# A change to a kernel

A Trainium2 kernel in Tile. Each change is traced through the code before it is run; then its result is given, and at the end why.

## The inputs

From the reference program:

~~~python
D_MODEL = 1024
BATCH = 1
SEQ = 128
DEPTH = 1
DEC_BATCH = 1
DEC_SEQ = 1024
PAST_LEN = 128
GRID_W = 64
N_ATT_HEADS = 8
DIFF_HEAD_DIM = 64
V_HEAD_DIM = 2 * DIFF_HEAD_DIM
QK_WIDTH = N_ATT_HEADS * 2 * DIFF_HEAD_DIM
D_ATT = N_ATT_HEADS * V_HEAD_DIM
D_LRU = 1024
N_LRU_BLOCKS = 8
LRU_BLOCK = D_LRU // N_LRU_BLOCKS
CONV_WIDTH = 4
LRU_C = 8.0
D_MIX = D_ATT + D_LRU
SPLITS = (QK_WIDTH, 2 * QK_WIDTH, 2 * QK_WIDTH + D_ATT, 2 * QK_WIDTH + 2 * D_ATT, 2 * QK_WIDTH + 2 * D_ATT + D_LRU)
D_IN_TOTAL = 2 * QK_WIDTH + 2 * D_ATT + 2 * D_LRU
ROPE_BASE = 10000.0
Q_BLOCK = 128
EPS = 1e-6
kernel_name = "hybrid_diffattn_rglru_prefix_step"
_drawn_inputs = setup_inputs
def setup_inputs(seed: int = 0) -> dict:
    key = jax.random.key(seed)
    ks = jax.random.split(key, 32)
    f32 = jnp.float32
    nrm = lambda k, s, sc: jax.random.normal(k, s, f32) * sc
    a0 = jax.random.uniform(ks[20], (DEPTH, 2, D_LRU), f32, 0.9, 0.999)
    s0 = a0 ** (1.0 / LRU_C)
    return {
        "x_prompt": nrm(ks[0], (BATCH, SEQ, D_MODEL), 1.0),
        "x_sample": nrm(ks[1], (DEC_BATCH, DEC_SEQ, D_MODEL), 1.0),
        "cache_k": nrm(ks[2], (DEC_BATCH, DEPTH, PAST_LEN, N_ATT_HEADS, 2 * DIFF_HEAD_DIM), 1.0),
        "cache_v": nrm(ks[3], (DEC_BATCH, DEPTH, PAST_LEN, N_ATT_HEADS, V_HEAD_DIM), 1.0),
        "state_lru": nrm(ks[4], (DEC_BATCH, DEPTH, 2, D_LRU), 0.5),
        "c": nrm(ks[5], (DEC_BATCH, D_MODEL), 1.0),
        "c_ctx": nrm(ks[6], (D_MODEL,), 1.0),
        "w_ada": nrm(ks[7], (DEPTH, D_MODEL, 3 * D_MODEL), 0.5 * D_MODEL ** -0.5),
        "b_ada": nrm(ks[8], (DEPTH, 3 * D_MODEL), 0.02),
        "g_pre": 1.0 + nrm(ks[9], (DEPTH, D_MODEL), 0.02),
        "w_in": nrm(ks[10], (DEPTH, D_MODEL, D_IN_TOTAL), D_MODEL ** -0.5),
        "lambda_q1": nrm(ks[11], (DEPTH, DIFF_HEAD_DIM), 0.1),
        "lambda_k1": nrm(ks[12], (DEPTH, DIFF_HEAD_DIM), 0.1),
        "lambda_q2": nrm(ks[13], (DEPTH, DIFF_HEAD_DIM), 0.1),
        "lambda_k2": nrm(ks[14], (DEPTH, DIFF_HEAD_DIM), 0.1),
        "g_subln": 1.0 + nrm(ks[15], (DEPTH, V_HEAD_DIM), 0.02),
        "conv_w": nrm(ks[16], (DEPTH, CONV_WIDTH, D_LRU), CONV_WIDTH ** -0.5),
        "conv_b": nrm(ks[17], (DEPTH, D_LRU), 0.02),
        "w_rgate": nrm(ks[18], (DEPTH, 2, N_LRU_BLOCKS, LRU_BLOCK, LRU_BLOCK), LRU_BLOCK ** -0.5),
        "b_rgate": nrm(ks[19], (DEPTH, 2, D_LRU), 0.02),
        "w_igate": nrm(ks[21], (DEPTH, 2, N_LRU_BLOCKS, LRU_BLOCK, LRU_BLOCK), LRU_BLOCK ** -0.5),
        "b_igate": nrm(ks[22], (DEPTH, 2, D_LRU), 0.02),
        "lru_lambda": jnp.log(s0) - jnp.log1p(-s0),
        "w_out": nrm(ks[23], (DEPTH, D_MIX, D_MODEL), D_MIX ** -0.5),
        "g_post": 1.0 + nrm(ks[24], (DEPTH, D_MODEL), 0.02),
    }
def setup_inputs(seed=0):
    import zlib
    import numpy as np
    out = dict(_drawn_inputs(seed))
    spreads = {}
    factors = {'cache_k': 8.0,
     'cache_v': 8.0,
     'state_lru': 3.653,
     'g_pre': 2.991,
     'lambda_q1': 3.533,
     'lambda_k1': 8.0,
     'lambda_q2': 8.0,
     'lambda_k2': 8.0,
     'g_subln': 26.343,
     'b_rgate': 8.0,
     'b_igate': 7.495,
     'g_post': 22.65}
    for name, (base, spread) in spreads.items():
        noise = np.random.default_rng([zlib.crc32(name.encode()), seed]).standard_normal(out[name].shape)
        drawn = base * np.exp(spread * noise) if base else spread * noise
        out[name] = __import__('jax').numpy.asarray(drawn.astype(out[name].dtype))
    for name, factor in factors.items():
        out[name] = (out[name] * factor).astype(out[name].dtype)
    return out
~~~

## The kernel

This version passes the check below. Parts that the changes do not touch are left out, as marked.

~~~python
from contextlib import ExitStack
import numpy as np
import concourse.bass as bass
import concourse.tile as tile
from concourse import mybir
from concourse._compat import with_exitstack
from concourse.masks import make_identity
F32 = mybir.dt.float32
F32R = mybir.dt.float32r
F16 = mybir.dt.float16
I32 = mybir.dt.int32
AF = mybir.ActivationFunctionType
# ... lines 13 to 16 left out
P = 128
D = 1024
KT = D // P
NH = 8
HD = 64
CTX = 128
LAT = 1024
T = CTX + LAT
CH = 384
NCH = T // CH
KEYS = CTX + LAT
NT = T // P
UW = 1158
UC = UW // 3
ULAT = 130
EPS = 1e-6
# ... lines 33 to 40 stand in the diff
    ("b_ada", 24), ("g_pre", 8), ("conv_w", 32), ("conv_b", 8), ("b_rgate", 16),
    ("b_igate", 16), ("lru_lambda", 16), ("state_lru", 16), ("g_subln", 1), ("cond", 16),
]
VEC_OFF = {}
_o = 0
for _n, _w in VEC_LAYOUT:
    VEC_OFF[_n] = (_o, _o + _w)
    _o += _w
NVEC = _o
@with_exitstack
def hybrid_step_kernel(ctx: ExitStack, tc: tile.TileContext, io):
    nc = tc.nc
    V, S, G, PE = nc.vector, nc.scalar, nc.gpsimd, nc.tensor
    const = ctx.enter_context(tc.tile_pool(name="const", bufs=1))
    dr = ctx.enter_context(tc.tile_pool(name="dr", bufs=1, space=DRAM))
    def f(ap):
        return ap.bitcast(F32)
    def move(out, in_):
        nc.sync.dma_start(out=f(out), in_=f(in_))
    def split_lo(eng, lo, val, hi):
        eng.tensor_tensor(out=lo, in0=val, in1=f(hi), op=ALU.subtract)
    def mm3(out, lh, ll, rh, rl, start, stop):
        PE.matmul(out, lhsT=lh, rhs=rh, start=start, stop=False)
        PE.matmul(out, lhsT=lh, rhs=rl, start=False, stop=False)
        PE.matmul(out, lhsT=ll, rhs=rh, start=False, stop=stop)
    qs = [dr.tile([P, 3, T], F32R, name=f"qs{h}") for h in range(NH)]
    ks = dr.tile([P, 2, NH, T + CTX], F32R, name="ks")
    vs = [dr.tile([P, 2, 2, 10, P], F16, name=f"vs{i}") for i in range(NH // 2)]
    sgs = [dr.tile([P, T], F32, name=f"sgs{h}") for h in range(NH)]
    mixg = [dr.tile([P, len(g), 2, T], F32R, name=f"mix{i}") for i, g in enumerate(GROUPS)]
    mix = {kt: mixg[i][:, j] for i, g in enumerate(GROUPS) for j, kt in enumerate(g)}
    gate_d = dr.tile([2, D], F32, name="gate_d")
    ctx.enter_context(tc.manual_schedule())
    vec = const.tile([P, NVEC], F32, name="vec")
    nc.sync.dma_start(out=vec, in_=io["vecs"])
# ... lines 76 to 78 left out
    ident = const.tile([P, P], F32, name="ident")
    onesf = const.tile([P, P], F32, name="onesf")
    epsc = const.tile([P, 1], F32, name="epsc")
    G.memset(onesf, 1.0)
    G.memset(epsc, EPS)
    make_identity(nc, ident)
    epsh = const.tile([P, NH], F32, name="epsh")
    lam = const.tile([P, 1], F32, name="lam")
    lsig = const.tile([P, 1], F32, name="lsig")
    gsub = const.tile([P, 1], F32, name="gsub")
# ... lines 89 to 96 left out
    def newton(k, x, y, t):
        yi = y.bitcast(I32)
        if k == 1:
            V.tensor_scalar(out=yi, in0=x.bitcast(I32), scalar1=1, scalar2=None, op0=ALU.logical_shift_right)
        elif k == 2:
            V.tensor_scalar(out=yi, in0=yi, scalar1=-1, scalar2=0x5F3759DF, op0=ALU.mult, op1=ALU.add)
        elif k == 3:
            V.tensor_scalar(out=x, in0=x, scalar1=-0.5, scalar2=None, op0=ALU.mult)
        elif k % 3 == 1:
            V.tensor_tensor(out=t, in0=y, in1=y, op=ALU.mult)
        elif k % 3 == 2:
            V.tensor_tensor(out=t, in0=t, in1=x, op=ALU.mult)
# ... lines 109 to 121 stand in the diff
        move(out=kts[h][:, mp], in_=ks[:, mp, h])
    def load_v(h):
        vts[h] = kp.tile([P, 2, 10, P], F16, tag="vt", name=f"vt{h}")
        nc.sync.dma_start(out=vts[h], in_=vs[h // 2][:, h % 2])
    def load_q(n):
        h, i = tiles[n]
        qts[h, i] = kp.tile([P, 3, P], F32R, tag="qt", name=f"qt{h}_{i}", bufs=5)
        move(out=qts[h, i], in_=qs[h][:, :, i * P:(i + 1) * P])
    with ExitStack() as pa:
        psa = pa.enter_context(tc.tile_pool(name="psa", bufs=1, space=PSUM))
        def big(name):
            return psa.tile([P, 3, 512], F32, tag="big", name=name)
        def small(name):
            return psa.tile([P, 512], F32, tag="small", name=name, bufs=5)
        hp = pa.enter_context(tc.tile_pool(name="hp", bufs=1))
        hTh = [hp.tile([P, T], F32R, name=f"hTh{k}") for k in range(KT)]
        hTl = [hp.tile([P, T], F32R, name=f"hTl{k}") for k in range(KT)]
        wp = pa.enter_context(tc.tile_pool(name="wp", bufs=2))
# ... lines 140 to 147 left out
        raws, wts = {}, {}
        cnt = {"load": 0, "split": 0, "tick": 0}
        def w_load():
            i = cnt["load"]
            if i < len(order):
                pair, m = order[i]
                raws[i] = wp.tile([P, KT, P], F32, tag="wraw", name=f"wraw{i}", bufs=3)
                nc.sync.dma_start(out=raws[i], in_=io["w_in"][2 * pair + m])
                cnt["load"] += 1
        def w_split():
            i = cnt["split"]
            if i < len(order):
                pair, m = order[i]
                if m == 0:
                    wts[pair] = tuple(wp.tile([P, 2, KT, P], F32R, tag=t, name=f"{t}{pair}") for t in ("whi", "wlo"))
                hi, lo = wts[pair]
                S.copy(out=hi[:, m], in_=raws[i])
                split_lo(G, lo[:, m], raws[i], hi[:, m])
# ... lines 166 to 168 left out
        def after(d, fn):
            later.setdefault(cnt["tick"] + d, []).append(fn)
        def tick():
            cnt["tick"] += 1
            for fn in later.pop(cnt["tick"], []):
                fn()
        def chunk(acc, pair, m, j, k0=0, k1=KT):
            hi, lo = wts[pair]
            c = slice(j * CH, (j + 1) * CH)
            for k in range(k0, k1):
                mm3(acc[:, :CH], hi[:, m, k], lo[:, m, k], hTh[k][:, c], hTl[k][:, c], k == 0, k == KT - 1)
        with ExitStack() as stp:
            sp = stp.enter_context(tc.tile_pool(name="sp", bufs=1))
            sw = stp.enter_context(tc.tile_pool(name="sw", bufs=2))
            wa, modr = {}, {}
            def load_wa(half, part, b0=0, b1=4):
                c = part * D + half * 512
                for b in range(b0, b1):
                    raw = sw.tile([P, 2, 512], F32, tag="wa", name=f"wa{half}{part}{b}", bufs=8)
                    nc.sync.dma_start(out=raw, in_=io["w_ada"][b * 256:(b + 1) * 256, c:c + 512]
                                      .rearrange("(k p) c -> p k c", p=P))
                    wa[half, part, b] = raw
            load_wa(0, 1)
            load_wa(0, 0, 0, 2)
            xt = [sp.tile([P, T], F32, name=f"xt{k}") for k in range(KT)]
            for k in range(KT):
                nc.sync.dma_start(out=xt[k], in_=io["xT"][:, k])
# ... lines 196 to 199 left out
            nc.sync.dma_start(out=lamv, in_=io["lamv"].to_broadcast([P, 4, HD]))
# ... lines 201 to 205 left out
            S.activation(out=cs, in_=cond, func=AF.Sigmoid)
            V.tensor_tensor(out=cs, in0=cs, in1=cond, op=ALU.mult)
            V.tensor_copy(out=csh, in_=cs)
            split_lo(V, csl, cs, csh)
            V.tensor_scalar(out=gsub, in0=vcol("g_subln"), scalar1=LAM_INIT - 1.0, scalar2=None, op0=ALU.mult)
            ba = VEC_OFF["b_ada"][0]
            gp = vcol("g_pre")
            modp = small("modp")
            ssq = small("ssq")
            rb = big("rb")
            modT = sp.tile([P, 16, 2], F32, name="modT")
            qsum = sp.tile([P, T], F32, name="qsum")
            xc = sp.tile([P, NT], F32, name="xc0")
            yc = sp.tile([P, NT], F32, name="yc0")
            tcol = sp.tile([P, NT], F32, name="tc0")
            def mod(half, part, b0=0, b1=4):
                for b in range(b0, b1):
                    raw = wa.pop((half, part, b))
                    for i in range(2):
                        PE.matmul(modp[0:2], lhsT=cs[:, 2 * b + i], rhs=raw[:, i], start=b == 0 and i == 0,
                                  stop=b == 3 and i == 1)
            def mod_rows(half, part):
                rows = modr[half, part] = sw.tile([2, 512], F32, tag="rows", name=f"rows{half}{part}", bufs=1)
# ... lines 229 to 256 left out
            def sqsum(k):
                sq = qsum if k == 0 else sw.tile([P, T], F32, tag="sq", name=f"sq{k}", bufs=2)
# ... lines 259 to 355 left out
        lp = lp_.enter_context(tc.tile_pool(name="lp", bufs=2, reuse_waits="tile"))
# ... lines 357 to 398 left out
        def gate(n, d, kind):
            b = blk[n]
            gwh, gwl = b["gw"]
            ga = big(f"ga{n}_{d}_{kind}")
            for j in range(3):
                c = slice(j * UC, (j + 1) * UC)
                mm3(ga[:, j, :UC], gwh[:, kind + d], gwl[:, kind + d], b["uh"][:, c], b["ul"][:, c], True, True)
            b0 = VEC_OFF["b_igate" if kind else "b_rgate"][0] + 8 * d + n
            gs = lp.tile([P, UW], F32, tag=f"gs{kind}", name=f"gs{n}_{d}_{kind}")
            S.activation(out=gs.rearrange("p (j c) -> p j c", j=3), in_=ga[:, :, :UC], func=AF.Sigmoid,
                         bias=vec[:, b0:b0 + 1])
            b[d, kind] = gs
# ... lines 411 to 441 left out
        def silu(pool, tag, name, accs):
            sg = pool.tile([P, T], F32, tag=tag, name=name)
# ... lines 444 to 450 left out
        def both(n):
            hf, hb = blk[n]["w", 0], blk[n]["w", 1]
            for a, b in ((0, CTX), (ULAT, ULAT + LAT)):
                G.tensor_tensor(out=hf[:, a:b], in0=hf[:, a:b], in1=hb[:, a:b], op=ALU.add)
        def mixed(n):
            sg, hf = blk[n]["sg"], blk[n]["w", 0]
            for a, b, o in ((0, CTX, 0), (CTX, T, ULAT - CTX)):
                V.tensor_tensor(out=sg[:, a:b], in0=sg[:, a:b], in1=hf[:, a + o:b + o], op=ALU.mult)
        def mix_split(n):
            sg = blk[n]["sg"]
# ... lines 461 to 486 left out
        for n in range(NH):
# ... lines 488 to 510 left out
            sg = silu(lp, "sg", f"lsg{n}", gaccs)
# ... lines 512 to 552 left out
        def cached_keys():
# ... lines 554 to 556 left out
            def send():
                for mp in range(2):
                    for part in range(2):
                        r = 64 * (mp ^ part)
                        move(out=ks[r:r + 64, mp, :, T:],
                             in_=cks[part][64 * mp:64 * mp + 64].rearrange("p (h c) -> p h c", h=NH))
# ... lines 563 to 571 left out
        def qk_block(which, h):
# ... lines 573 to 596 left out
            def send():
                hi, lo = d["hl"]
                if which == 0:
                    for m2 in range(2):
                        for r in (slice(0, 64), slice(64, 128)):
                            move(out=qs[h][r, m2], in_=hi[64 * m2:64 * m2 + 64])
                    move(out=qs[h][:, 2], in_=lo)
                else:
                    for mp in range(2):
                        for part, val in enumerate((hi, lo)):
                            r = 64 * (mp ^ part)
                            move(out=ks[r:r + 64, mp, h, 0:T], in_=val[64 * mp:64 * mp + 64])
# ... lines 609 to 611 left out
        def v_block(pr):
# ... lines 613 to 620 left out
            for t in range(NT):
                acc = small(f"v{pr}_{t}")
                a3 = acc[:, :2 * P].rearrange("p (m c) -> p m c", m=2)
                c = slice(t * P, (t + 1) * P)
                for k in range(KT):
                    mm3(a3, hTh[k][:, c], hTl[k][:, c], hi[:, :, k], lo[:, :, k], k == 0, k == KT - 1)
                for m in range(2):
                    S.copy(out=vf[m][:, t], in_=acc[:, m * P:(m + 1) * P])
                vmax(t)
                if t == 0:
                    for m in range(2):
                        nc.sync.dma_start(out=io["o_v"][:, (2 * pr + m) * P:(2 * pr + m + 1) * P], in_=vf[m][:, 0])
# ... lines 633 to 641 left out
            def peak():
                tp = small(f"vmt{pr}")
                PE.transpose(tp[0:2, :P], vm, ident)
# ... lines 645 to 649 left out
                V.tensor_scalar(out=vb, in0=onesf[0:2], scalar1=vr, scalar2=VSC, op0=ALU.mult, op1=ALU.mult)
            def spread():
                tp = small(f"vmu{pr}")
                PE.transpose(tp[:, 0:2], vb, ident[0:2, 0:2])
                V.tensor_copy(out=sgv, in_=tp[:, 0:2])
                V.scalar_tensor_tensor(out=epsh[:, 2 * pr:2 * pr + 2], in0=sgv, scalar=EPS, in1=sgv, op0=ALU.mult,
                                       op1=ALU.mult)
            def halves():
                d["v16"] = []
                for m in range(2):
                    v16 = lp.tile([P, 2, 10, P], F16, tag="gs2", name=f"v16_{pr}_{m}")
                    S.activation(out=v16[:, 0], in_=vf[m], func=AF.Copy, scale=sgv[:, m:m + 1])
                    V.scalar_tensor_tensor(out=v16[:, 1], in0=vf[m], scalar=sgv[:, m:m + 1], in1=v16[:, 0],
                                           op0=ALU.mult, op1=ALU.subtract)
                    d["v16"].append(v16)
            def send():
                for m in range(2):
                    nc.sync.dma_start(out=vs[pr][:, m], in_=d["v16"][m])
# ... lines 668 to 671 left out
            after(4, send)
        grow = {}
        def gate_step(i):
            half, k = divmod(i, KT)
            c = slice(half * 512, (half + 1) * 512)
            if k % 2 == 0:
                grow["raw"] = lp.tile([P, 2, 512], F32, tag="sg", name=f"gwa{i}")
                nc.sync.dma_start(out=grow["raw"], in_=io["w_ada"][k * P:(k + 2) * P, 2 * D + half * 512:2 * D + half * 512 + 512]
                                  .rearrange("(k p) c -> p k c", p=P))
            raw = grow["raw"][:, k % 2]
            def split():
                hi = grow["hi"] = lp.tile([P, 512], F32R, tag="gwh", name=f"gwah{i}", bufs=1)
                lo = grow["lo"] = lp.tile([P, 512], F32R, tag="gwl", name=f"gwal{i}", bufs=1)
                S.copy(out=hi, in_=raw)
                split_lo(V, lo, raw, hi)
            def mult():
                if k == 0:
                    grow["acc"] = small(f"gacc{half}")
                acc = grow["acc"]
                mm3(acc[0:2], csh[:, k], csl[:, k], grow["hi"], grow["lo"], k == 0, k == KT - 1)
                if k == KT - 1:
                    b_ = lp.tile([2, 2, 512], F32, tag="gw", name=f"gb{half}", bufs=1)
                    nc.sync.dma_start(out=b_[:, 0], in_=io["b_gate"][:, c].to_broadcast([2, 512]))
                    nc.sync.dma_start(out=b_[:, 1], in_=io["g_post"][:, c].to_broadcast([2, 512]))
                    V.tensor_tensor(out=b_[:, 0], in0=acc[0:2], in1=b_[:, 0], op=ALU.add)
                    V.tensor_tensor(out=b_[:, 0], in0=b_[:, 0], in1=b_[:, 1], op=ALU.mult)
                    nc.sync.dma_start(out=gate_d[:, c], in_=b_[:, 0])
# ... lines 699 to 702 left out
        for pr in range(NH // 2):
# ... lines 704 to 707 left out
        def g_block(pool, h):
            gaccs = []
            for j in range(NCH):
                acc = small(f"ga{h}_{j}")
                chunk(acc, 12 + h // 2, h % 2, j)
                gaccs.append(acc)
# ... lines 714 to 716 left out
            sg = silu(pool, "sg", f"sg{h}", gaccs)
            silu_mult(sg, gaccs)
            after(1, lambda: nc.sync.dma_start(out=sgs[h], in_=sg))
        g_block(lp, 0)
        for _ in range(3):
            tick()
        lp_.close()
        kp = ctx.enter_context(tc.tile_pool(name="kp", bufs=2, side="right", reuse_waits="tile"))
        gp_ = pa.enter_context(tc.tile_pool(name="gp", bufs=2, reuse_waits="tile"))
        for n in range(2):
            load_k(0, n)
# ... lines 728 to 735 stand in the diff
    with ExitStack() as pb:
        psb = pb.enter_context(tc.tile_pool(name="psb", bufs=2, space=PSUM))
        op = pb.enter_context(tc.tile_pool(name="op", bufs=1, reuse_waits="tile"))
        acc_o = [op.tile([P, D], F32, name=f"acc{t}") for t in range(NT)]
        def big(name):
            return psb.tile([P, 3, 512], F32, tag="big", name=name)
# ... lines 742 to 786 stand in the diff
                return (0, CTX) if i == 0 else (CTX, KEYS)
            def scores(n, mp):
                h, i = tiles[n]
                key0, nk = geom(i)
# ... lines 791 to 797 stand in the diff
                w_ = min(CH, nk)
                sps = big(f"s{n}_{mp}")
                rows = slice(64 * mp, 64 * mp + 64)
                qt, kt_ = qts[h, i], kts[h]
                for j in range(nk // w_):
                    c = slice(key0 + j * w_, key0 + (j + 1) * w_)
                    PE.matmul(sps[:, j, :w_], lhsT=qt[:, mp], rhs=kt_[:, mp, c], start=True, stop=False)
                    PE.matmul(sps[:, j, :w_], lhsT=qt[rows, 2], rhs=kt_[rows, mp, c], start=False, stop=True)
                sv = sps[:, :nk // w_, :w_]
                V.tensor_reduce(out=d["mx"][:, mp:mp + 1], in_=sv, axis=AX.XY, op=ALU.max, negate=True)
                if mp == 0:
                    V.tensor_scalar(out=d["mx"][:, 0:1], in0=d["mx"][:, 0:1], scalar1=lsig, scalar2=None, op0=ALU.add)
                e_ = kp.tile([P, KEYS], F32, tag=f"e{mp}", name=f"e{n}_{mp}")
                S.activation(out=e_[:, :nk].rearrange("p (j c) -> p j c", c=w_), in_=sv, func=AF.Exp,
                             bias=d["mx"][:, mp:mp + 1], accum_out=total)
                d["e", mp] = e_[:, :nk]
            def recip(n):
                d = st[n]
                h, i = tiles[n]
                d["fa"] = kb.tile([P, 1], F32, tag="fa", name=f"fa{n}", bufs=4)
                V.reciprocal(out=d["fa"], in_=d["sm"])
                V.scalar_tensor_tensor(out=d["fa"], in0=d["fa"], scalar=lam, in1=kqs[h][:, i:i + 1], op0=ALU.mult,
                                       op1=ALU.mult)
            def combine(n):
                d = st[n]
                h, i = tiles[n]
                nk = geom(i)[1]
                e0, e1 = d["e", 0], d["e", 1]
                V.scalar_tensor_tensor(out=e1, in0=e1, scalar=d["fa"], in1=e0, op0=ALU.mult, op1=ALU.subtract)
                a16 = kp.tile([P, 2 * KEYS], F16, tag="a16", name=f"a16_{n}")
                S.copy(out=a16[:, 0:nk], in_=e1)
                G.tensor_tensor(out=a16[:, nk:2 * nk], in0=e1, in1=a16[:, 0:nk], op=ALU.subtract)
                d["t16"] = kb.tile([P, 2 * NT, P], F16, tag="t16", name=f"t16_{n}", bufs=5)
                nc.sync.dma_start_transpose(out=d["t16"][:, :2 * nk // P], in_=a16[:, :2 * nk])
# ... lines 832 to 838 stand in the diff
                for j in range(nkt):
                    vj = 0 if i == 0 else j + 1
# ... lines 841 to 977 stand in the diff
                xr = res.pop(t)
                r0 = kb.tile([P, 1], F32, tag="fa", name=f"r0{t}", bufs=4)
                V.reciprocal(out=r0, in_=rt)
                V.tensor_scalar(out=ss, in0=ss, scalar1=1.0 / D, scalar2=EPS, op0=ALU.mult, op1=ALU.add)
                V.tensor_tensor(out=ss, in0=ss, in1=r0, op=ALU.mult)
                V.scalar_tensor_tensor(out=ss, in0=ss, scalar=-0.5, in1=r0, op0=ALU.mult, op1=ALU.mult)
# ... lines 984 to 999 stand in the diff
    inv = (np.float32(10000.0) ** (-np.arange(nf, dtype=np.float32) * np.float32(2.0) / np.float32(half))).astype(np.float32)
    t = np.arange(LAT)
    row = (t // GRID_W).astype(np.float32)
    col = (t % GRID_W).astype(np.float32)
    tab = np.zeros((2, P, LAT), np.float32)
    for p in range(P):
        d = p % HD
        pos = row if d < half else col
        ang = pos * inv[d % nf]
        tab[0, p] = np.cos(ang)
        tab[1, p] = np.sin(ang) * np.float32(-1.0 if (d % half) < nf else 1.0)
    return tab
_OUTS = [("o_p", (CTX, D)), ("o_s", (LAT, D)), ("o_k", (CTX, D)), ("o_v", (CTX, D)), ("o_state", (P, 16))]
def _layouts(inputs):
    a = {k: np.asarray(v) for k, v in inputs.items()}
    fm = lambda v, n: v.reshape(n, P).T
    cond = np.stack([a["c"].reshape(KT, P), a["c_ctx"].reshape(KT, P)], axis=1).reshape(2 * KT, P).T
# ... lines 1017 to 1022 left out
    xp, xs = a["x_prompt"].reshape(CTX, D), a["x_sample"].reshape(LAT, D)
    xT = np.concatenate([xp, xs], axis=0).T.reshape(KT, P, T).transpose(1, 0, 2)
    out = {
        "vecs": np.concatenate([parts[n] for n, _ in VEC_LAYOUT], axis=1),
# ... lines 1027 to 1031 left out
        "w_ada": a["w_ada"].reshape(D, 3 * D),
        "b_gate": a["b_ada"].reshape(1, 3 * D)[:, 2 * D:],
        "g_post": a["g_post"].reshape(1, D),
        "w_in": a["w_in"].reshape(KT, P, 48, P).transpose(2, 1, 0, 3),
        "cache_kT": a["cache_k"].reshape(CTX, NH, P).transpose(2, 1, 0),
        "cache_v": a["cache_v"].reshape(CTX, D),
        "w_rgate": a["w_rgate"].reshape(2, NH, P, P),
        "w_igate": a["w_igate"].reshape(2, NH, P, P),
        "w_out": a["w_out"].reshape(2 * D, D),
    }
    return {k: np.ascontiguousarray(v) for k, v in out.items()}
def kernel(**inputs):
# ... lines 1044 to 1048 left out
    arrays, io = {}, {}
    for name, arr in host.items():
        arrays[f"in_{name}_dram"] = arr
        io[name] = nc.dram_tensor(f"in_{name}_dram", arr.shape, mybir.dt.from_np(arr.dtype), kind="ExternalInput").ap()
    for name, shape in _OUTS:
        io[name] = nc.dram_tensor(f"out_{name}_dram", shape, F32, kind="ExternalOutput").ap()
    with _tile.TileContext(nc) as tc:
        hybrid_step_kernel(tc, io)
    r = _run(nc, [arrays], core_ids=[0]).results[0]
    got = {name: r[f"out_{name}_dram"] for name, _ in _OUTS}
    state = np.ascontiguousarray(got["o_state"].T.reshape(1, 1, 2, D))
    return (got["o_p"].reshape(1, CTX, D), got["o_s"].reshape(1, LAT, D),
            got["o_k"].reshape(1, 1, CTX, NH, P), got["o_v"].reshape(1, 1, CTX, NH, P), state)
~~~

## The check

Each version is built for the chip and then run in the instruction-level simulator with its race detector on. The run must end, and the outputs must be finite and agree with the reference within bounds. A version can fail by a data race, a semaphore race, a deadlock, NaN or inf, wrong values, a read of memory that it has not written, or a refusal by the build. The simulator fills memory that was never written with NaN and refuses most reads of bytes that still belong to an earlier tile. Tile gives a tile its slot at its first write; tiles of one tag take their slots in the order in which the code first writes them, while other ready work may be reordered; a deadlock over slots is found when the kernel is built.

## Change 1, to the kernel above

~~~diff
--- before.py
+++ after.py
@@ -33,8 +33,14 @@
 SC = 32.0
 LAM_INIT = 0.2
 GRID_W = 64
-GROUPS = [(8, 9, 10, 11), (12, 13, 14, 15), (0, 1, 2, 3), (4, 5), (6,)]
-STARTS = (4, 27, 51)
+GROUPS = [(8, 9, 10, 11), (12, 13, 14, 15), (0, 1, 2, 3), (4, 5)]
+DELAYS = (0, 1, 1, 2, 2, 3, 4, 5)
+def _unit_periods():
+    out = []
+    for count, a, b in ((36, 2, 48), (18, 49, 71)):
+        out += [a + u * (b - a) // count for u in range(count)]
+    return out
+UNIT_PERIODS = _unit_periods()
 LAG = 4
 VSC = 2.0 ** 14
 VEC_LAYOUT = [
@@ -109,13 +115,13 @@
         else:
             V.scalar_tensor_tensor(out=y, in0=t, scalar=1.5, in1=y, op0=ALU.add, op1=ALU.mult)
     NEWTON = range(1, 13)
-    tiles = [(h, i) for h in range(NH) for i in range(NT)]
+    tiles = [(h, i) for h in range(NH - 1) for i in range(NT)] + [(NH - 1, i) for i in (3, 4, 5, 6, 7, 8, 1, 2, 0)]
     NTL = len(tiles)
     kts, vts, qts, ots, kqs, st = {}, {}, {}, {}, {}, {}
     wo_raws = {}
-    def load_wo(kt):
-        wo_raws[kt] = kp.tile([P, D], F32, tag="wor", name=f"wor{kt}", bufs=2)
-        nc.sync.dma_start(out=wo_raws[kt], in_=io["w_out"][kt * P:(kt + 1) * P])
+    def load_wo(kt, half):
+        wo_raws[kt, half] = kp.tile([P, 512], F32, tag="wor", name=f"wor{kt}_{half}", bufs=4)
+        nc.sync.dma_start(out=wo_raws[kt, half], in_=io["w_out"][kt * P:(kt + 1) * P, half * 512:(half + 1) * 512])
     def load_k(h, mp):
         if mp == 0:
             kts[h] = kp.tile([P, 2, T + CTX], F32R, tag="kt", name=f"kt{h}")
@@ -728,8 +734,8 @@
         for n in range(4):
             load_q(n)
         load_v(0)
-        load_wo(8)
-        load_wo(9)
+        for kt in GROUPS[0]:
+            load_wo(kt, 0)
         for h in range(1, NH):
             g_block(gp_, h)
         tick()
@@ -742,45 +748,40 @@
         def small(name, tag):
             return psb.tile([P, 512], F32, tag=tag, name=name, bufs=1)
         wts = {}
-        def split_wo(kt):
-            wh = op.tile([P, D], F32R, tag="woh", name=f"woh{kt}", bufs=4)
-            wl = op.tile([P, D], F32R, tag="wol", name=f"wol{kt}", bufs=4)
-            S.copy(out=wh, in_=wo_raws[kt])
-            split_lo(G, wl, wo_raws[kt], wh)
-            wts[kt] = (wh, wl)
+        def split_wo(kt, half, eng=G):
+            wh = op.tile([P, 512], F32R, tag="woh", name=f"woh{kt}_{half}", bufs=8)
+            wl = op.tile([P, 512], F32R, tag="wol", name=f"wol{kt}_{half}", bufs=8)
+            S.copy(out=wh, in_=wo_raws[kt, half])
+            split_lo(eng, wl, wo_raws[kt, half], wh)
+            wts[kt, half] = (wh, wl)
         lts = {}
         def load_lt(g, t):
-            lt = op.tile([P, 4, 2, P], F32R, tag="lt", name=f"lt{g[0]}_{t}", bufs=3)
-            move(out=lt[:, :len(g)].rearrange("p k s c -> p (k s) c"),
-                 in_=mixg[GROUPS.index(g)][:, :, :, t * P:(t + 1) * P].rearrange("p k s c -> p (k s) c"))
-            lts[g, t] = lt
+            lts[g, t] = op.tile([P, 4, 2, P], F32R, tag="lt", name=f"lt{g}_{t}", bufs=4)
+            move(out=lts[g, t].rearrange("p k s c -> p (k s) c"),
+                 in_=mixg[g][:, :, :, t * P:(t + 1) * P].rearrange("p k s c -> p (k s) c"))
+        def load_lt_pair(ts):
+            tile_ = op.tile([P, 2, 4, P], F32R, tag="lt", name=f"lt3_{ts[0]}", bufs=4)
+            for a, t in enumerate(ts):
+                move(out=tile_[:, a], in_=mixg[3][:, :, :, t * P:(t + 1) * P].rearrange("p k s c -> p (k s) c"))
+                lts[3, t] = tile_[:, a].rearrange("p (k s) c -> p k s c", k=2)
         def out_mms(po, g, t, half):
-            lt = lts[g, t]
-            c = slice(half * 512, (half + 1) * 512)
-            for i, kt in enumerate(g):
-                wh, wl = wts[kt]
-                mm3(po, lt[:, i, 0], lt[:, i, 1], wh[:, c], wl[:, c], i == 0, i == len(g) - 1)
+            lt, kts_ = lts[g, t], GROUPS[g]
+            for i, kt in enumerate(kts_):
+                wh, wl = wts[kt, half]
+                mm3(po, lt[:, i, 0], lt[:, i, 1], wh, wl, i == 0, g < 3 and i == len(kts_) - 1)
         def out_mms_last(po, t, half):
-            tc_, c = slice(t * P, (t + 1) * P), slice(half * 512, (half + 1) * 512)
-            for i, (kt, m) in enumerate(((6, last["mix6"]), (7, last["mix7"]))):
-                wh, wl = wts[kt]
-                mm3(po, m[:, 0, tc_], m[:, 1, tc_], wh[:, c], wl[:, c], i == 0, i == 1)
+            tc_ = slice(t * P, (t + 1) * P)
+            for kt in (6, 7):
+                m = last[kt]
+                wh, wl = wts[kt, half]
+                mm3(po, m[:, 0, tc_], m[:, 1, tc_], wh, wl, False, kt == 7)
         def out_evac(po, first, t, half):
             dst = acc_o[t][:, half * 512:(half + 1) * 512]
             if first:
                 S.copy(out=dst, in_=po)
             else:
                 V.tensor_tensor(out=dst, in0=dst, in1=po, op=ALU.add)
-        bank = {"i": 0}
         last = {}
-        def tail_unit(g, t, half):
-            b = bank["i"] = bank["i"] + 1
-            po = big(f"tb{b}")[:, 0] if b % 2 else small(f"tb{b}", "po" if b % 4 else "pv")
-            if g:
-                out_mms(po, g, t, half)
-            else:
-                out_mms_last(po, t, half)
-            out_evac(po, False, t, half)
         with ExitStack() as at:
             kb = at.enter_context(tc.tile_pool(name="kb", bufs=1, reuse_waits="tile"))
             def geom(i):
@@ -791,7 +792,7 @@
                 if mp == 0:
                     st[n] = {"mx": kb.tile([P, 2], F32, tag="mx", name=f"mx{n}", bufs=4),
                              "sm": kb.tile([P, 1], F32, tag="sm", name=f"sm{n}", bufs=4)}
-                    if i == 0:
+                    if n % NT == 0:
                         kqs[h] = kb.tile([P, NT], F32, tag="kq", name=f"kq{h}", bufs=3)
                 d = st[n]
                 total = d["sm"] if mp else kqs[h][:, i:i + 1]
@@ -832,7 +833,7 @@
             def pv(n):
                 h, i = tiles[n]
                 nkt = geom(i)[1] // P
-                if i == 0:
+                if n % NT == 0:
                     ots[h] = kb.tile([P, T], F32, tag="ot", name=f"ot{h}", bufs=2)
                 vt, t16 = vts[h], st[n]["t16"]
                 acc = small(f"pv{n}", "pv")
@@ -841,137 +842,189 @@
                     mm3(acc[:, :P], vt[:, 0, vj], vt[:, 1, vj], t16[:, j], t16[:, nkt + j], j == 0, j == nkt - 1)
                 S.copy(out=ots[h][:, i * P:(i + 1) * P], in_=acc[:, :P])
                 del st[n]
+            heads = {}
+            def head(h):
+                heads[h] = {"y": kb.tile([P, NT], F32, tag="y_", name=f"y_{h}", bufs=2),
+                            "tt": kb.tile([P, NT], F32, tag="tt", name=f"tt{h}", bufs=2),
+                            "xc": kb.tile([P, NT], F32, tag="xc", name=f"xc{h}", bufs=2)}
+            def gates(h):
+                heads[h]["sg"] = kb.tile([P, T], F32, tag="x2", name=f"sga{h}")
+                nc.sync.dma_start(out=heads[h]["sg"], in_=sgs[h])
+            def squares(h, sq, t0, t1):
+                d = heads[h]
+                d["sq"] = sq
+                S.activation(out=sq, in_=ots[h][:, t0 * P:t1 * P], func=AF.Square)
+                kq, tt = kqs[h][:, t0:t1], d["tt"][:, t0:t1]
+                V.tensor_tensor(out=tt, in0=kq, in1=kq, op=ALU.mult)
+                V.tensor_scalar(out=tt, in0=tt, scalar1=epsh[:, h:h + 1], scalar2=None, op0=ALU.mult)
+            def sums(h, t0, t1):
+                d = heads[h]
+                so = small(f"so{h}_{t0}", "pv")
+                for j in range(t1 - t0):
+                    PE.matmul(so[:, j:j + 1], lhsT=d["sq"][:, j * P:(j + 1) * P], rhs=onesf[:, 0:1], start=True, stop=True)
+                V.scalar_tensor_tensor(out=d["xc"][:, t0:t1], in0=so[:, :t1 - t0], scalar=1.0 / P, in1=d["tt"][:, t0:t1],
+                                       op0=ALU.mult, op1=ALU.add)
+            def root(h, k, t0, t1):
+                d = heads[h]
+                newton(k, d["xc"][:, t0:t1], d["y"][:, t0:t1], d["tt"][:, t0:t1])
+            def scale(h, j):
+                d = heads[h]
+                rp = small(f"rp{h}_{j}", "pv")
+                for i in range(3):
+                    PE.matmul(rp[:, i * P:(i + 1) * P], lhsT=d["y"][:, 3 * j + i:3 * j + i + 1].to_broadcast([P, P]), rhs=ident,
+                              start=True, stop=True)
+                ot = ots[h][:, j * CH:(j + 1) * CH]
+                V.scalar_tensor_tensor(out=ot, in0=ot, scalar=gsub, in1=rp[:, :CH], op0=ALU.mult, op1=ALU.mult)
+            def gate(h, eng, c):
+                ot = ots[h][:, c]
+                eng.tensor_tensor(out=ot, in0=ot, in1=heads[h]["sg"][:, c], op=ALU.mult)
+            def store(h, eng, mo, c):
+                ot = ots[h][:, c]
+                S.copy(out=mo[:, 0, c], in_=ot)
+                split_lo(eng, mo[:, 1, c], ot, mo[:, 0, c])
+            whole = slice(0, T)
             def head_end(h):
-                ot = ots[h]
                 d = {}
-                y_ = kb.tile([P, NT], F32, tag="y_", name=f"y_{h}")
-                tt = kb.tile([P, NT], F32, tag="tt", name=f"tt{h}")
-                xc = kb.tile([P, NT], F32, tag="xc", name=f"xc{h}")
-                def squares():
-                    d["mo"] = kb.tile([P, 2, T], F32R, tag="mo", name=f"amo{h}")
-                    d["sq"] = f(d["mo"][:, 0])
-                    if h == NH - 1:
-                        d["sq"] = kp.tile([P, T], F32, tag="a16", name="osq7")
-                    S.activation(out=d["sq"], in_=ot, func=AF.Square)
-                    d["sg"] = kb.tile([P, T], F32, tag="x2", name=f"sga{h}")
-                    nc.sync.dma_start(out=d["sg"], in_=sgs[h])
-                    V.tensor_tensor(out=tt, in0=kqs[h], in1=kqs[h], op=ALU.mult)
-                    V.tensor_scalar(out=tt, in0=tt, scalar1=epsh[:, h:h + 1], scalar2=None, op0=ALU.mult)
-                def sums():
-                    so = small(f"so{h}", "pv")
-                    for j in range(NT):
-                        PE.matmul(so[:, j:j + 1], lhsT=d["sq"][:, j * P:(j + 1) * P], rhs=onesf[:, 0:1], start=True,
-                                  stop=True)
-                    V.scalar_tensor_tensor(out=xc, in0=so[:, :NT], scalar=1.0 / P, in1=tt, op0=ALU.mult, op1=ALU.add)
-                def scale(j):
-                    rp = small(f"rp{h}_{j}", "pv")
-                    for i in range(3):
-                        PE.matmul(rp[:, i * P:(i + 1) * P], lhsT=y_[:, 3 * j + i:3 * j + i + 1].to_broadcast([P, P]), rhs=ident,
-                                  start=True, stop=True)
-                    c = slice(j * CH, (j + 1) * CH)
-                    V.scalar_tensor_tensor(out=ot[:, c], in0=ot[:, c], scalar=gsub, in1=rp[:, :CH], op0=ALU.mult, op1=ALU.mult)
-                def gate(eng):
-                    eng.tensor_tensor(out=ot, in0=ot, in1=d["sg"], op=ALU.mult)
-                def store(eng):
-                    S.copy(out=d["mo"][:, 0], in_=ot)
-                    split_lo(eng, d["mo"][:, 1], ot, d["mo"][:, 0])
-                def send():
-                    if h < NH - 1:
-                        move(out=mix[h], in_=d["mo"])
+                def begin():
+                    head(h)
+                    gates(h)
+                    if h < NH - 2:
+                        d["mo"] = kb.tile([P, 2, T], F32R, tag="mo", name=f"amo{h}")
+                        squares(h, f(d["mo"][:, 0]), 0, NT)
                     else:
-                        last["mix7"] = d["mo"]
-                eng = V if h == NH - 1 else G
-                steps = [(0, squares), (1, sums)]
-                steps += [(2, (lambda k=k: newton(k, xc, y_, tt))) for k in NEWTON]
-                steps += [(3 + j, (lambda j=j: scale(j))) for j in range(3)]
-                steps += [(5, lambda: gate(eng)), (6, lambda: store(eng)), (7, send)]
+                        squares(h, kb.tile([P, T], F32, tag="mo", name=f"osq{h}"), 0, NT)
+                def end(eng):
+                    if h < NH - 2:
+                        store(h, eng, d["mo"], whole)
+                    else:
+                        last[h] = kp.tile([P, 2, T], F32R, tag="kt", name=f"mix{h}")
+                        store(h, eng, last[h], whole)
+                steps = [(0, begin), (1, lambda: sums(h, 0, NT))]
+                steps += [(2, (lambda k=k: root(h, k, 0, NT))) for k in NEWTON]
+                steps += [(3 + j, (lambda j=j: scale(h, j))) for j in range(3)]
+                steps += [(5, lambda: gate(h, G, whole)), (6, lambda: end(G))]
+                if h < NH - 2:
+                    steps += [(7, lambda: move(out=mix[h], in_=d["mo"]))]
                 return steps
+            def third(j):
+                h, t0, t1, c = NH - 1, 3 * j, 3 * j + 3, slice(j * CH, (j + 1) * CH)
+                return ([(lambda: squares(h, kp.tile([P, CH], F32, tag="qt", name=f"osq7_{j}", bufs=5), t0, t1))],
+                        [(lambda: sums(h, t0, t1))] + [(lambda k=k: root(h, k, t0, t1)) for k in NEWTON],
+                        [(lambda: scale(h, j)), (lambda: gate(h, V, c)), (lambda: store(h, V, last[h], c))])
             sched, early = {}, {}
             def at_period(n, fn):
                 sched.setdefault(n, []).append(fn)
+            def before(n, fn):
+                early.setdefault(n, []).append(fn)
+            hs = (0, 1)
+            turn = [(t, hf) for hf in hs for t in range(3)]
+            turn += [(t, hf) for t in range(3, 6) for hf in hs]
+            turn += [(t, hf) for hf in hs for t in range(6, NT)]
+            units = [(g, t, hf) for g in range(3) for t, hf in turn]
             unit_at = {}
-            for g, start in zip(GROUPS, STARTS):
-                for i, kt in enumerate(g):
-                    if kt > 9 or kt < 8:
-                        early.setdefault(start - 5 + i, []).append((lambda kt=kt: load_wo(kt)))
-                    at_period(start - 4 + i, (lambda kt=kt: split_wo(kt)))
-                for t in range(NT):
-                    early.setdefault(start - 3 + 2 * t, []).append((lambda g=g, t=t: load_lt(g, t)))
-                for u in range(2 * NT):
-                    unit_at[start + u] = (g, u // 2, u % 2)
-            for i, kt in enumerate((4, 5, 6, 7)):
-                at_period(67 + i, (lambda kt=kt: load_wo(kt)))
-                at_period(70 + i, (lambda kt=kt: split_wo(kt)))
+            when = {}
+            for u, x in enumerate(units):
+                n = UNIT_PERIODS[u]
+                unit_at.setdefault(n, []).append(x)
+                when[x] = n
+            for hf in hs:
+                for g in range(4):
+                    kts_ = GROUPS[g] if g < 3 else (4, 5, 6, 7)
+                    if g == 0:
+                        for i, kt in enumerate(kts_):
+                            if hf:
+                                before(0, (lambda kt=kt: load_wo(kt, 1)))
+                            at_period(-2 + 2 * hf, (lambda kt=kt, hf=hf, i=i: split_wo(kt, hf, V if i % 2 else G)))
+                        continue
+                    q = when[g - 1, NT - 1, hf]
+                    for i, kt in enumerate(kts_):
+                        before(q - 3 + i if hf == 0 else q - 2 + i, (lambda kt=kt, hf=hf: load_wo(kt, hf)))
+                        if q + 1 < NTL:
+                            at_period(q + 1 + i // 2, (lambda kt=kt, hf=hf: split_wo(kt, hf)))
+            firsts, lasts = {}, {}
+            for g, t, hf in units:
+                firsts.setdefault((g, t), when[g, t, hf])
+                lasts[g, t] = when[g, t, hf]
+            seq = sorted(firsts, key=lambda k: (firsts[k], k))
+            for i, k in enumerate(seq):
+                free = lasts[seq[i - 4]] + 1 if i >= 4 else -2
+                n = max(free, firsts[k] - 3)
+                assert n < firsts[k], (k, n, firsts[k])
+                before(n, (lambda k=k: load_lt(*k)))
+            for a, ts in enumerate(((3, 4), (5, 6), (7, 8), (0, 1))):
+                before(lasts[seq[len(seq) - 4 + a]] + 1, (lambda ts=ts: load_lt_pair(ts)))
+            def run(fns):
+                for fn in fns:
+                    fn()
+            thirds = {}
+            def begin_last():
+                head(NH - 1)
+                last[NH - 1] = kb.tile([P, 2, T], F32R, tag="mo", name="mix7")
+                for j in range(3):
+                    thirds[j] = third(j)
+            at_period(NTL - 2, lambda: (begin_last(), run(thirds[1][0])))
+            before(NTL - 1, lambda: gates(NH - 1))
+            at_period(NTL - 1, lambda: run(thirds[1][1]))
+            at_period(NTL, lambda: run(thirds[1][2]))
             for n in range(-6, 0):
-                for fn in early.get(n, []) + sched.get(n, []):
-                    fn()
-            for t in range(NT):
-                early.setdefault(NTL - 3 + t, []).append((lambda t=t: load_lt(GROUPS[3], t)))
-            pending = None
-            drain = [(GROUPS[3], t, half) for t in range(NT) for half in range(2)]
-            n = 0
-            while n <= NTL + LAG + 8:
-                if pending:
-                    out_evac(*pending)
-                    pending = None
-                for fn in early.get(n, []):
-                    fn()
-                if n == NTL + LAG + 3:
-                    last["mix6"] = kp.tile([P, 2, T], F32R, tag="kt", name="mix6")
-                    move(out=last["mix6"], in_=mix[6])
+                run(early.get(n, []) + sched.get(n, []))
+            pending = []
+            def period(n):
+                for x in pending:
+                    out_evac(*x)
+                del pending[:]
+                run(early.get(n, []))
                 if n < NTL:
-                    h, i = tiles[n]
+                    h = n // NT
                     if n and n + 3 < NTL:
                         load_q(n + 3)
                     if h + 1 < NH:
-                        if i in (2, 4):
-                            load_k(h + 1, (i - 2) // 2)
-                        elif i == 6:
+                        if n % NT in (2, 4):
+                            load_k(h + 1, (n % NT - 2) // 2)
+                        elif n % NT == 6:
                             load_v(h + 1)
                     scores(n, 0)
-                if 0 <= n - LAG < NTL:
-                    pv(n - LAG)
-                    if tiles[n - LAG][1] == NT - 1:
-                        for delay, fn in head_end(tiles[n - LAG][0]):
-                            at_period(n + 1 + delay, fn)
+                m = n - LAG
+                if 0 <= m < NTL:
+                    pv(m)
+                    if m % NT == NT - 1 and m < NTL - 1:
+                        for delay, fn in head_end(m // NT):
+                            at_period(n + 1 + (delay if m // NT < NH - 2 else DELAYS[delay]), fn)
                 if 0 <= n - 1 < NTL:
                     recip(n - 1)
-                if n < NTL:
-                    pass
-                if 0 <= n - 1 < NTL:
                     combine(n - 1)
                 if n < NTL:
                     scores(n, 1)
-                if n in unit_at:
-                    g, t, half = unit_at[n]
-                    po = small(f"po{g[0]}_{t}_{half}", "po")
+                for a, (g, t, half) in enumerate(unit_at.get(n, [])):
+                    if a:
+                        out_evac(*pending.pop())
+                    po = small(f"po{g}_{t}_{half}", "po")
                     out_mms(po, g, t, half)
-                    pending = (po, g is GROUPS[0], t, half)
-                if n >= NTL and drain:
-                    for u in drain[:2]:
-                        tail_unit(*u)
-                    del drain[:2]
-                for fn in sched.get(n, []):
-                    fn()
-                n += 1
-            if pending:
-                out_evac(*pending)
-            gb = kp.tile([P, 2, D], F32, tag="kt", name="gb")
-            for w in range(2):
-                nc.sync.dma_start(out=gb[:, w], in_=gate_d[w:w + 1].to_broadcast([P, D]))
-            fin = {}
+                    pending.append((po, g == 0, t, half))
+                run(sched.get(n, []))
+            for n in range(NTL):
+                period(n)
+            torder = [i for _, i in tiles[-NT:]]
+            gb = {}
+            res, fin = {}, {}
             def residual(t):
-                xr = kp.tile([P, D], F32, tag=f"e{t % 2}", name=f"xr{t}")
+                k = torder.index(t)
+                pool, tag = (kp, f"e{k % 2}") if k < 4 else (kb, "t16")
+                xr = pool.tile([P, D], F32, tag=tag, name=f"xr{t}", bufs=2 if k < 4 else 5)
                 nc.sync.dma_start(out=xr, in_=io["x_prompt"] if t == 0 else io["x_sample"][(t - 1) * P:t * P])
-                return xr
+                res[t] = xr
+            def gate_rows():
+                gb["t"] = kp.tile([P, 2, D], F32, tag="kt", name="gb")
+                for w in range(2):
+                    nc.sync.dma_start(out=gb["t"][:, w], in_=gate_d[w:w + 1].to_broadcast([P, D]))
+                gb["junk"] = kp.tile([P, D], F32, tag="vt", name="junk")
             def finish_stats(t):
-                sq = kb.tile([P, D], F32, tag="x2", name=f"fsq{t}")
                 ss = kb.tile([P, 1], F32, tag="mx", name=f"ss{t}", bufs=4)
-                S.activation(out=sq, in_=acc_o[t], func=AF.Square, accum_out=ss)
+                S.activation(out=gb["junk"], in_=acc_o[t], func=AF.Square, accum_out=ss)
                 rt = kb.tile([P, 1], F32, tag="sm", name=f"frt{t}", bufs=4)
                 S.activation(out=rt, in_=ss, func=AF.Sqrt, scale=1.0 / D, bias=epsc)
                 og = kp.tile([P, D], F32, tag="a16", name=f"og{t}")
-                G.tensor_tensor(out=og, in0=acc_o[t], in1=gb[:, 1 if t == 0 else 0], op=ALU.mult)
+                G.tensor_tensor(out=og, in0=acc_o[t], in1=gb["t"][:, 1 if t == 0 else 0], op=ALU.mult)
                 fin[t] = (ss, rt, og)
             def finish(t):
                 ss, rt, og = fin.pop(t)
@@ -984,16 +1037,55 @@
                 V.scalar_tensor_tensor(out=r0, in0=ss, scalar=1.5, in1=r0, op0=ALU.add, op1=ALU.mult)
                 V.scalar_tensor_tensor(out=xr, in0=og, scalar=r0, in1=xr, op0=ALU.mult, op1=ALU.add)
                 nc.sync.dma_start(out=io["o_p"] if t == 0 else io["o_s"][(t - 1) * P:t * P], in_=xr)
-            res = {t: residual(t) for t in range(4)}
-            for t in range(NT):
-                for half in range(2):
-                    tail_unit(None, t, half)
+            openp = {}
+            def opened(half):
+                b = big(f"open{half}")
+                for a, t in enumerate(torder[:3]):
+                    openp[t, half] = b[:, a]
+                    out_mms(b[:, a], 3, t, half)
+            def closed(t):
+                for half in hs:
+                    out_mms_last(openp[t, half], t, half)
+                    out_evac(openp[t, half], False, t, half)
                 finish_stats(t)
-                if t:
-                    finish(t - 1)
-                    if t + 3 < NT:
-                        res[t + 3] = residual(t + 3)
-            finish(NT - 1)
+            bank = {"i": 0}
+            def whole_unit(t, half):
+                b = bank["i"] = bank["i"] + 1
+                po = big(f"tb{b}")[:, 0] if b % 3 else small(f"tb{b}", "po")
+                out_mms(po, 3, t, half)
+                out_mms_last(po, t, half)
+                out_evac(po, False, t, half)
+            for i, kt in enumerate((4, 5, 6, 7)):
+                split_wo(kt, 1, V if i % 2 else G)
+            period(NTL)
+            opened(0)
+            run(thirds[2][0])
+            period(NTL + 1)
+            gate_rows()
+            opened(1)
+            run(thirds[2][1])
+            period(NTL + 2)
+            for t in torder[:4]:
+                residual(t)
+            closed(torder[0])
+            run(thirds[2][2])
+            period(NTL + 3)
+            run(thirds[0][0])
+            closed(torder[1])
+            finish(torder[0])
+            run(thirds[0][1])
+            load_lt_pair((2,))
+            for t in torder[4:]:
+                residual(t)
+            closed(torder[2])
+            run(thirds[0][2])
+            finish(torder[1])
+            for k, t in enumerate(torder[3:]):
+                for half in hs:
+                    whole_unit(t, half)
+                finish_stats(t)
+                finish(torder[k + 2])
+            finish(torder[-1])
 def _rope_tables():
     half = HD // 2
     nf = half // 2
~~~

### Trace

1. The hunks, in order.
 - Constants: `GROUPS` loses `(6,)`, so `mixg` has four DRAM tiles. `DELAYS` and `UNIT_PERIODS` are new.
 - `tiles`: head 7 runs i = 3..8, 1, 2, 0. `load_wo` now loads halves of [P, 512]: tag `wor`, 4 slots.
 - Preload: four half-0 raws of group 0.
 - `split_wo` works per half: tags `woh`/`wol`, 8 slots of [P, 512]. `load_lt` has 4 slots, `load_lt_pair` shares tag `lt`, and `out_mms` leaves group 3 open for `out_mms_last`.
 - `kqs` and `ots` are made at `n % NT == 0`.
 - Head end is cut into helpers; `third(j)` finishes head 7 by thirds. Tags are `mo`, `x2`, `qt`, `kt`, `y_`, `tt`, `xc`. A new schedule of units, loads and splits follows, then `period(n)`.
 - Tail: second-half splits, `opened`, `closed`, `whole_unit`; tags `kt` (gb), `vt` (junk), `t16` and `e*` (residuals).

2. Unit periods. `a + u * (b - a) // count` gives 2 + 46u//36 for u = 0..35: 2, 3, 4, 5, 7, ..., 46. Group 2 gives 49 + 22u//18: 49, 50, ..., and for u = 17, 374//18 = 20, so 69. All are distinct, so the `if a:` branch never runs. The last unit is at 69 and `period(70)` evacuates it.

3. Does the new assert on `lt` fire? In group 0 the firsts are 2, 3, 4, 9, 12, 14, 17, 18, 19 and the lasts 5, 7, 8, 10, 13, 16, 21, 22, 23. For t=4, free = 6 and n = 9 < 12. For t=7, free = 11 and n = 15. Group 1 t=1: first 26, free 22, n = 23. Group 2 t=1: first 50, free 45, n = 47. The assert holds at each of these, and the load order follows `seq`.

4. Weights of groups 0 to 2. Group 0 is split at -2 and 0, with first uses at 2 (half 0) and 5 (half 1). For group 1, q = 19 and 23: loads at 16..19 and 21..24, splits at 20, 20, 21, 21 and 24, 24, 25, 25. Raw 0 of half 1 arrives at 21 into the slot split at 20; raw 2 arrives at 23 after its split at 21. First uses are 25 and 28. For group 2, q = 42 and 46, with splits ending at 44 and 48 before units at 49 and 52. The eight `woh` slots rotate so that each overwritten half has had its last unit. This closes.

5. Weights 4..7. For half 0, q = `when[2, 8, 0]`, u = 14: 49 + 308//18 = 66. Loads are at 63..66, splits at 67, 67, 68, 68. For half 1, q = `when[2, 8, 1]` = 69: loads at 67..70. The guard `if q + 1 < NTL:` reads 70 < 72, which is true. So `split_wo(kt, 1)` is scheduled at 70, 70, 71, 71, and `period(70)` and `period(71)` run it by `run(sched.get(n, []))`.

6. Is that split unique? After the loop stands
 `for i, kt in enumerate((4, 5, 6, 7)): split_wo(kt, 1, V if i % 2 else G)`.
 Each of the four half-1 matrices is split a second time. Counting `woh` tiles: groups 0, 1 and 2 make 8 each (0..23). Half 0 of 4..7 makes 24..27. Half 1 at 70 and 71 makes 28..31. The tail makes 32..35. With `bufs=8`, all eight slots then hold 24..31, and tile 32 needs a slot from among them.

7. Can any of tiles 24..31 be released by then? Tiles 28..31 are superseded in `wts` and nothing reads them beyond `split_lo`, so they could be free; but in rotation tile 32 follows tile 24, which is `woh4_0`. Its readers come later in the code: `opened(0)` reads `wts[4, 0]`, and `whole_unit(t, 0)` reads it to the last t. If only the oldest slot is taken, tile 32 waits for `whole_unit`. If any free slot is taken, 28..31 serve, since their last accessor is the `split_lo` at 70 or 71. The two cases differ, and the printed lines do not show the pool's choice.

8. The rotating case followed out. The tail's `S.copy(out=wh, ...)` waits for the last `whole_unit(torder[-1], 0)`. On PE, `closed(torder[0])` with half 1 precedes it and reads `wts[6, 1]`, the tile that copy must write. The Trainium skill says that MATMULs start and complete in program order and that ScalarE's queue is strict FIFO. PE waits for ScalarE and ScalarE for PE: a cycle, which the build finds.

9. DRAM sources of group 3. `load_lt_pair` for (3, 4) is placed at `lasts[seq[-4]] + 1`. `seq[-4]` is (2, 5), whose last unit is u = 11: 49 + 242//18 = 62, so 63. It reads `mixg[3][:, :, :, ...]`, both k, meaning mixes 4 and 5. Head 5 is tiles 45..53; `pv(53)` is at n = 57, and delay 7 puts `move(out=mix[5], in_=d["mo"])` at 65. Mix 4 is sent at 49 + 7 = 56. Does anything write mix 5 before period 63? Head 5's `end` is at 64 and its move at 65; no other printed line writes `mix[5]`. The read is therefore emitted two periods before the write. Dependencies follow code order, so the move would wait for the read, and the load reads unwritten DRAM. The pairs at 68, 69 and 70 come after the move and are sound.

10. Head 6. `begin` at 67, `sums` and newton at 68, scales at 69, 69, 70, gate at 70, `end` at 71. `osq6` takes `mo` after `amo5` was sent at 65. `mix6` takes `kt` after `kt6`, last scored at n = 62. `gates(7)` at 71 follows the `x2` read at 70. This closes.

11. Head 7. Third 1 needs i = 3..5, tiles 63..65; `pv(65)` is at 69 and the squares at 70. Third 2 needs tile 68, `pv` at 72, run after `period(72)`. Third 0 needs tile 71, `pv` at 75, run after `period(75)`. `osq7_*` is 1536 bytes, equal to `qt`, in the slots after qt71. `closed(3)` follows `thirds[1][2]` at 72, and t=6..8 follow `thirds[2][2]`. This closes.

12. Tail buffers. `gb` takes the slot of `kt7`, last scored at 71. `junk` (4096 bytes) fits `vt` (5120) in the slot of `vt6`. `lt` for t = 2 takes the slot of (3, 4), read by both `opened` calls before. Each open bank column begins with `i == 0` and is its own bank of `big`, so no group clears another's bits.

13. Ranking. Two faults stand. The duplicated split puts four further tiles on `woh` and `wol` while four of the eight slots hold weights still to be read; in rotation it is a cycle found at the build. The load of mix 5 before it is written is certain in code order, but appears only in simulation. The build comes first, so a deadlock is the leading forecast, with the unwritten read next if the pool hands out the idle slots.

Verdict before the run: it deadlocks (chance of passing: 3 in 100).

### Result

The version produced NaN or inf.

~~~text
NonfiniteError: mix2_83 has 32768 nan elements, 25%
~~~

## Trying a fix

The message names DRAM tile `mix2`, `mixg[2]`, which holds heads 0 to 3. A `load_lt` reads 128 x 4 x 2 x 128 = 131072 elements; 32768, or 25%, is one head. Head 3 ends with `pv(35)` at period 39, so delay 7 sends `mix[3]` at 40 + 7 = 47, in `sched`. `firsts` for group 2, t = 0 and 1, are 49 and 50, so `firsts[k] - 3` loads them at 46 and 47, and `early` runs before `sched`. The start of 49 in `_unit_periods` and that line set it off; the old kernel loaded from 51 - 3 = 48. The repair can floor group 2 loads at 48, still below 49. The same slip is step 9's pair (3, 4), loaded at 63 before `mix[5]` goes at 65: floor 66. Flooring the loads keeps the unit schedule.

~~~diff
--- before.py
+++ after.py
@@ -949,9 +949,9 @@
             for i, k in enumerate(seq):
                 free = lasts[seq[i - 4]] + 1 if i >= 4 else -2
-                n = max(free, firsts[k] - 3)
+                n = max(free, firsts[k] - 3, NT * 4 + LAG + 8 if k[0] == 2 else -2)
                 assert n < firsts[k], (k, n, firsts[k])
                 before(n, (lambda k=k: load_lt(*k)))
             for a, ts in enumerate(((3, 4), (5, 6), (7, 8), (0, 1))):
-                before(lasts[seq[len(seq) - 4 + a]] + 1, (lambda ts=ts: load_lt_pair(ts)))
+                before(max(lasts[seq[len(seq) - 4 + a]] + 1, NT * 6 + LAG + 8), (lambda ts=ts: load_lt_pair(ts)))
             def run(fns):
                 for fn in fns:
~~~

The floors come to 36 + 12 = 48 and 54 + 12 = 66, each one period after the move. Loads for t = 0, 1, 2 now all stand at 48, in `seq` order, and the assert holds with 48 < 49. The pairs stand at 66, 68, 69, 70, so the slot order of `lt` is unchanged and no tile is added. The doubled half-1 split got through the build and rewrites equal values. The main risk is an unseen tail fault that the NaN hid. Chance of passing: 85 in 100.

The patched version passed the check.

The run confirms that the two floors together clear the NaN and that no slot deadlock follows; the patched version was not run on a chip. It cures the early reads without extra order, since 48 and 66 are the first `early` turns after the sends. Prefetch is given up: t = 0 and 1 keep one and two periods of lead, not three. The pair's hunk was not tested alone. The doubled half-1 split is left to remove.

## Why change 1 failed

The deciding rule is that Tile takes dependencies in code order, so a load emitted before the write does not wait for that write. Head 3's quarter of the read is then of DRAM that the program has not yet filled, and the later move waits for that read.

Before the change, `STARTS` 51 protected group 2, and the loads of `GROUPS[3]` began at `NTL - 3` = 69, after mix 5's move.

A chip would be harmed (not run): the program itself reads old DRAM bytes, so group 2's products for t = 0 and t = 1 are wrong, and so are group 3's for t = 3 and t = 4.

The trace in hindsight. Step 3 is the miss. It computed "Group 2 t=1: first 50, free 45, n = 47" and asked only whether the assert holds. It assumed that the source was ready, though step 9 made exactly the missing comparison for head 5.

Step 9 stands: the (3, 4) pair at 63 precedes mix 5's move at 65, and the patched version moves the pair to 66. The mix 3 read simply comes earlier.

Steps 5 and 6 found the second split of 4..7 correctly, but step 13 ranked a deadlock that step 7 had left open. The patched version keeps that duplicate split and passes the check, so it is wasted work, not a cycle in this kernel; likely the idle slots of tiles 28..31 serve.

To carry over. When a hand-written schedule moves loads of a DRAM scratch tile earlier, compute for every producer the period of its store and for every consumer the period of its first load, including which runs first inside a period; a slot assert does not test this.
